# Retention stage: ordering the GpSimd forward rotary pass after the backward state sweep

A Trainium2 kernel in raw Bass, reviewed for correctness before it was run.

## The reference

~~~python
import jax, jax.numpy as jnp
from jax import lax
import numpy as np
D_MODEL = 1024
BATCH = 1
SEQ = 256
DEPTH = 2
DEC_BATCH = 1
DEC_SEQ = 2048
PAST_LEN = 256
GRID_W = 64
HEAD_DIM = 64
N_GROUPS = 4
GROUP_W = D_MODEL // N_GROUPS
A_HEADS = GROUP_W // HEAD_DIM
A_KV = max(1, A_HEADS // 2)
B_HEADS = GROUP_W // HEAD_DIM
C_HEADS = GROUP_W // HEAD_DIM
D_HEADS = GROUP_W // HEAD_DIM
WINDOW = 128
QBLK = 128
NA_ROWS = 8
NA_COLS = 16
NA_QCOLS = 16
NA_KCOLS = 32
NCB = GRID_W // NA_QCOLS
CHUNK = 64
ROPE_BASE = 10000.0
EPS = 1e-6
NEG = -1e30
LB_FLOOR = 1e-30
IN_WIDTHS = (GROUP_W, A_KV * HEAD_DIM, A_KV * HEAD_DIM, GROUP_W,
             GROUP_W, GROUP_W, GROUP_W, GROUP_W,
             GROUP_W, GROUP_W, GROUP_W, GROUP_W,
             GROUP_W, GROUP_W, GROUP_W, GROUP_W, GROUP_W)
IN_WIDTH = sum(IN_WIDTHS)
kernel_name = 'hybrid_diffusion_parallel_heads_step'
def rmsnorm(x, g):
    x32 = x.astype(jnp.float32)
    y = x32 * lax.rsqrt(jnp.mean(x32 * x32, axis=-1, keepdims=True) + EPS)
    return (y * g.astype(jnp.float32)).astype(x.dtype)
def adaln(cvec, w, b):
    m = jax.nn.silu(cvec) @ w + b
    return jnp.split(m, 3, axis=-1)
def rope_2d(x):
    bsz, slen, nh, hd = x.shape
    t = jnp.arange(slen)
    half = hd // 2
    nf = half // 2
    freqs = ROPE_BASE ** (-jnp.arange(nf, dtype=jnp.float32) / nf)
    def rot(xa, pos):
        ang = pos.astype(jnp.float32)[:, None] * freqs[None, :]
        cos = jnp.cos(ang)[None, :, None, :]
        sin = jnp.sin(ang)[None, :, None, :]
        x1, x2 = xa[..., :nf], xa[..., nf:]
        return jnp.concatenate([x1 * cos - x2 * sin, x2 * cos + x1 * sin], axis=-1)
    x32 = x.astype(jnp.float32)
    out = jnp.concatenate([rot(x32[..., :half], t // GRID_W), rot(x32[..., half:], t % GRID_W)], axis=-1)
    return out.astype(x.dtype)
def split_branches(h, w_in):
    bsz, slen = h.shape[:2]
    parts = jnp.split(h @ w_in, np.cumsum(IN_WIDTHS)[:-1].tolist(), axis=-1)
    return [p.reshape(bsz, slen, -1, HEAD_DIM) for p in parts]
def finish(x, outs, gates, w_out, g_post, gate_mod):
    bsz, slen = x.shape[:2]
    mixed = jnp.concatenate(
        [(o.astype(x.dtype) * jax.nn.silu(g)).reshape(bsz, slen, GROUP_W) for o, g in zip(outs, gates)], axis=-1)
    return x + gate_mod * rmsnorm(mixed @ w_out, g_post)
def dense_attn(q, k, v, sink):
    bsz, slen, nh, hd = q.shape
    nkv = k.shape[2]
    grp = nh // nkv
    nb = slen // QBLK
    nk = k.shape[1]
    qb = jnp.moveaxis(q.reshape(bsz, nb, QBLK, nkv, grp, hd), 1, 0)
    def block(qi):
        s = jnp.einsum('bqkgd,bskd->bkgqs', qi, k, preferred_element_type=jnp.float32) * hd ** -0.5
        if sink is not None:
            sk = jnp.broadcast_to(sink.astype(jnp.float32).reshape(1, nkv, grp, 1, 1), s.shape[:-1] + (1,))
            s = jnp.concatenate([s, sk], axis=-1)
        p = jax.nn.softmax(s, axis=-1)[..., :nk].astype(v.dtype)
        return jnp.einsum('bkgqs,bskd->bqkgd', p, v)
    o = lax.map(block, qb)
    return jnp.moveaxis(o, 0, 1).reshape(bsz, slen, nh, hd)
def window_attn(q, k, v, k_ctx, v_ctx, sink):
    bsz, slen, nh, hd = q.shape
    nkv = k.shape[2]
    grp = nh // nkv
    nb = slen // QBLK
    qb = q.reshape(bsz, nb, QBLK, nkv, grp, hd)
    def band(t):
        tp = jnp.pad(t, ((0, 0), (QBLK, QBLK), (0, 0), (0, 0))).reshape(bsz, nb + 2, QBLK, nkv, hd)
        return jnp.concatenate([tp[:, :-2], tp[:, 1:-1], tp[:, 2:]], axis=2)
    kb, vb = band(k), band(v)
    blk = np.arange(nb)[:, None]
    qpos = blk * QBLK + np.arange(QBLK)[None, :]
    kpos = (blk - 1) * QBLK + np.arange(3 * QBLK)[None, :]
    mask = ((kpos[:, None, :] >= 0) & (kpos[:, None, :] < slen)
            & (np.abs(qpos[:, :, None] - kpos[:, None, :]) <= WINDOW))
    scale = hd ** -0.5
    s_loc = jnp.einsum('bnqkgd,bnskd->bnkgqs', qb, kb, preferred_element_type=jnp.float32) * scale
    s_loc = jnp.where(mask[None, :, None, None], s_loc, NEG)
    s_ctx = jnp.einsum('bnqkgd,bskd->bnkgqs', qb, k_ctx, preferred_element_type=jnp.float32) * scale
    sk = jnp.broadcast_to(sink.astype(jnp.float32).reshape(1, 1, nkv, grp, 1, 1), s_loc.shape[:-1] + (1,))
    p = jax.nn.softmax(jnp.concatenate([s_loc, s_ctx, sk], axis=-1), axis=-1).astype(v.dtype)
    nloc = 3 * QBLK
    nctx = k_ctx.shape[1]
    o = (jnp.einsum('bnkgqs,bnskd->bnqkgd', p[..., :nloc], vb)
         + jnp.einsum('bnkgqs,bskd->bnqkgd', p[..., nloc:nloc + nctx], v_ctx))
    return o.reshape(bsz, slen, nh, hd)
def neighborhood_attn(q, k, v, k_ctx, v_ctx, rpb):
    bsz, slen, nh, hd = q.shape
    rows = slen // GRID_W
    wr = min(NA_ROWS, rows)
    r = np.arange(rows)
    row_idx = np.clip(r - wr // 2, 0, rows - wr)[:, None] + np.arange(wr)[None, :]
    kcol0 = np.clip(np.arange(NCB) * NA_QCOLS - (NA_KCOLS - NA_QCOLS) // 2, 0, GRID_W - NA_KCOLS)
    col_idx = kcol0[:, None] + np.arange(NA_KCOLS)[None, :]
    qcol = np.arange(NCB)[:, None] * NA_QCOLS + np.arange(NA_QCOLS)[None, :]
    qws = np.clip(qcol - NA_COLS // 2, 0, GRID_W - NA_COLS)
    col_ok = ((col_idx[:, None, :] >= qws[:, :, None])
              & (col_idx[:, None, :] < qws[:, :, None] + NA_COLS))
    nkeys = wr * NA_KCOLS
    mask = np.broadcast_to(col_ok[:, :, None, :], (NCB, NA_QCOLS, wr, NA_KCOLS)).reshape(NCB, NA_QCOLS, nkeys)
    ri = (row_idx - r[:, None]) + NA_ROWS - 1
    ci = np.clip(col_idx[:, None, :] - qcol[:, :, None], -(NA_COLS - 1), NA_COLS - 1) + NA_COLS - 1
    bias = rpb.astype(jnp.float32)[:, ri[:, None, None, :, None], ci[None, :, :, None, :]]
    bias = jnp.transpose(bias.reshape(nh, rows, NCB, NA_QCOLS, nkeys), (1, 2, 0, 3, 4))
    def gather(t):
        t5 = t.reshape(bsz, rows, GRID_W, nh, hd)
        g = t5[:, row_idx[:, None, :, None], col_idx[None, :, None, :]]
        return g.reshape(bsz, rows, NCB, nkeys, nh, hd)
    kb, vb = gather(k), gather(v)
    qb = q.reshape(bsz, rows, NCB, NA_QCOLS, nh, hd)
    scale = hd ** -0.5
    s_loc = jnp.einsum('brcqhd,brckhd->brchqk', qb, kb, preferred_element_type=jnp.float32) * scale + bias[None]
    s_loc = jnp.where(mask[None, None, :, None], s_loc, NEG)
    s_ctx = jnp.einsum('brcqhd,bshd->brchqs', qb, k_ctx, preferred_element_type=jnp.float32) * scale
    p = jax.nn.softmax(jnp.concatenate([s_loc, s_ctx], axis=-1), axis=-1).astype(v.dtype)
    o = (jnp.einsum('brchqk,brckhd->brcqhd', p[..., :nkeys], vb)
         + jnp.einsum('brchqs,bshd->brcqhd', p[..., nkeys:], v_ctx))
    return o.reshape(bsz, slen, nh, hd)
def _chunks(t, nc):
    bsz, slen, nh, d = t.shape
    return jnp.moveaxis(t.astype(jnp.float32).reshape(bsz, nc, CHUNK, nh, d), 1, 0)
def retention_scan(q, k, v, log_gamma, s0):
    bsz, slen, nh, _ = q.shape
    nc = slen // CHUNK
    lg = log_gamma.astype(jnp.float32)
    idx = jnp.arange(CHUNK, dtype=jnp.float32)
    dist = idx[:, None] - idx[None, :]
    decay = jnp.where(dist >= 0, jnp.exp(jnp.maximum(dist, 0.0)[None] * lg[:, None, None]), 0.0)
    q_decay = jnp.exp((idx[:, None] + 1.0) * lg[None, :])
    k_decay = jnp.exp((CHUNK - 1.0 - idx)[:, None] * lg[None, :])
    chunk_decay = jnp.exp(CHUNK * lg)
    def step(state, inp):
        qc, kc, vc = inp
        scores = jnp.einsum('bqhd,bkhd->bhqk', qc, kc) * decay
        intra = jnp.einsum('bhqk,bkhe->bqhe', scores, vc)
        cross = jnp.einsum('bqhd,bhde->bqhe', qc, state) * q_decay[None, :, :, None]
        new = (state * chunk_decay[None, :, None, None]
               + jnp.einsum('bkhd,bkhe->bhde', kc * k_decay[None, :, :, None], vc))
        return new, intra + cross
    s_fin, o = lax.scan(step, s0.astype(jnp.float32), (_chunks(q, nc), _chunks(k, nc), _chunks(v, nc)))
    return jnp.moveaxis(o, 0, 1).reshape(bsz, slen, nh, v.shape[-1]), s_fin
def hgrn2_scan(q, log_f, k, v, s0):
    bsz, slen, nh, _ = q.shape
    nc = slen // CHUNK
    causal = jnp.tril(jnp.ones((CHUNK, CHUNK), dtype=bool))
    def step(state, inp):
        qc, lfc, kc, vc = inp
        b = jnp.cumsum(lfc, axis=1)
        diff = b[:, :, None] - b[:, None, :]
        w = jnp.where(causal[None, :, :, None, None], jnp.exp(jnp.minimum(diff, 0.0)), 0.0)
        attn = jnp.einsum('bihd,bjhd,bijhd->bhij', qc, kc, w)
        intra = jnp.einsum('bhij,bjhe->bihe', attn, vc)
        cross = jnp.einsum('bihd,bhde->bihe', qc * jnp.exp(b), state)
        b_last = b[:, -1]
        new = (state * jnp.exp(b_last)[..., None]
               + jnp.einsum('bjhd,bjhe->bhde', kc * jnp.exp(b_last[:, None] - b), vc))
        return new, intra + cross
    xs = (_chunks(q, nc), _chunks(log_f, nc), _chunks(k, nc), _chunks(v, nc))
    s_fin, o = lax.scan(step, s0.astype(jnp.float32), xs)
    return jnp.moveaxis(o, 0, 1).reshape(bsz, slen, nh, v.shape[-1]), s_fin
def retention_branch(q, k, v, log_gamma, s0_f, s0_b):
    k = k * HEAD_DIM ** -0.5
    o_f, s_f = retention_scan(q, k, v, log_gamma[0], s0_f)
    o_b, s_b = retention_scan(q[:, ::-1], k[:, ::-1], v[:, ::-1], log_gamma[1], s0_b)
    o = o_f + o_b[:, ::-1]
    mu = jnp.mean(o, axis=-1, keepdims=True)
    var = jnp.mean(jnp.square(o - mu), axis=-1, keepdims=True)
    o = (o - mu) * lax.rsqrt(var + EPS)
    return o, jnp.stack([s_f, s_b], axis=1)
def hgrn2_branch(q, z_f, z_b, v, lb, s0_f, s0_b):
    q = jax.nn.silu(q)
    def forget(z, lbd):
        lbd = jnp.maximum(lbd, LB_FLOOR)
        log_f = jnp.logaddexp(jnp.log(lbd), jnp.log1p(-lbd) + jax.nn.log_sigmoid(z.astype(jnp.float32)))
        return log_f, 1.0 - jnp.exp(log_f)
    lf_f, k_f = forget(z_f, lb[0])
    o_f, s_f = hgrn2_scan(q, lf_f, k_f, v, s0_f)
    lf_b, k_b = forget(z_b[:, ::-1], lb[1])
    o_b, s_b = hgrn2_scan(q[:, ::-1], lf_b, k_b, v[:, ::-1], s0_b)
    o = o_f + o_b[:, ::-1]
    o = o * lax.rsqrt(jnp.mean(o * o, axis=-1, keepdims=True) + EPS)
    return o, jnp.stack([s_f, s_b], axis=1)
def context_layer(x, c_ctx, w_ada_l, b_ada_l, g_pre_l, g_post_l, w_in_l, w_out_l, sink_l, log_gamma_l, lb_l):
    shift, scale, gate = adaln(c_ctx, w_ada_l, b_ada_l)
    h = rmsnorm(x, g_pre_l) * (1.0 + scale) + shift
    aq, ak, av, ag, bq, bk, bv, bg, cq, ck, cv, cg, dq, dzf, dzb, di, dg = split_branches(h, w_in_l)
    bsz = x.shape[0]
    zc = jnp.zeros((bsz, C_HEADS, HEAD_DIM, HEAD_DIM), jnp.float32)
    zd = jnp.zeros((bsz, D_HEADS, HEAD_DIM, HEAD_DIM), jnp.float32)
    o_a = dense_attn(aq, ak, av, sink_l)
    o_b = dense_attn(bq, bk, bv, None)
    o_c, s_c = retention_branch(cq, ck, cv, log_gamma_l, zc, zc)
    o_d, s_d = hgrn2_branch(dq, dzf, dzb, di, lb_l, zd, zd)
    x = finish(x, (o_a, o_b, o_c, o_d), (ag, bg, cg, dg), w_out_l, g_post_l, gate)
    return x, (ak, av, bk, bv, s_c, s_d)
def latent_layer(x, c, ca_k, ca_v, cb_k, cb_v, st_c, st_d, w_ada_l, b_ada_l, g_pre_l, g_post_l,
                 w_in_l, w_out_l, sink_l, rpb_l, log_gamma_l, lb_l):
    shift, scale, gate = [m[:, None, :] for m in adaln(c, w_ada_l, b_ada_l)]
    h = rmsnorm(x, g_pre_l) * (1.0 + scale) + shift
    aq, ak, av, ag, bq, bk, bv, bg, cq, ck, cv, cg, dq, dzf, dzb, di, dg = split_branches(h, w_in_l)
    o_a = window_attn(rope_2d(aq), rope_2d(ak), av, ca_k, ca_v, sink_l)
    o_b = neighborhood_attn(bq, bk, bv, cb_k, cb_v, rpb_l)
    o_c, _ = retention_branch(rope_2d(cq), rope_2d(ck), cv, log_gamma_l, st_c[:, 0], st_c[:, 1])
    o_d, _ = hgrn2_branch(dq, dzf, dzb, di, lb_l, st_d[:, 0], st_d[:, 1])
    return finish(x, (o_a, o_b, o_c, o_d), (ag, bg, cg, dg), w_out_l, g_post_l, gate)
def setup_inputs(seed: int = 0) -> dict:
    key = jax.random.key(seed)
    ks = jax.random.split(key, 20)
    nrm = jax.random.normal
    f32 = jnp.float32
    ret_init = jnp.log(2.0 ** (5.0 + jnp.arange(C_HEADS, dtype=f32)) - 1.0)
    return {
        'x_prompt': nrm(ks[0], (BATCH, SEQ, D_MODEL), f32),
        'x_sample': nrm(ks[1], (DEC_BATCH, DEC_SEQ, D_MODEL), f32),
        'c': nrm(ks[2], (DEC_BATCH, D_MODEL), f32),
        'cache_win_k': nrm(ks[3], (DEC_BATCH, DEPTH, PAST_LEN, A_KV, HEAD_DIM), f32),
        'cache_win_v': nrm(ks[4], (DEC_BATCH, DEPTH, PAST_LEN, A_KV, HEAD_DIM), f32),
        'cache_na_k': nrm(ks[5], (DEC_BATCH, DEPTH, PAST_LEN, B_HEADS, HEAD_DIM), f32),
        'cache_na_v': nrm(ks[6], (DEC_BATCH, DEPTH, PAST_LEN, B_HEADS, HEAD_DIM), f32),
        'state_ret': nrm(ks[7], (DEC_BATCH, DEPTH, 2, C_HEADS, HEAD_DIM, HEAD_DIM), f32),
        'state_hgrn': nrm(ks[8], (DEC_BATCH, DEPTH, 2, D_HEADS, HEAD_DIM, HEAD_DIM), f32),
        'c_ctx': nrm(ks[9], (D_MODEL,), f32),
        'w_ada': nrm(ks[10], (DEPTH, D_MODEL, 3 * D_MODEL), f32) * D_MODEL ** -0.5,
        'b_ada': nrm(ks[11], (DEPTH, 3 * D_MODEL), f32) * 0.02,
        'g_pre': 1.0 + 0.02 * nrm(ks[12], (DEPTH, D_MODEL), f32),
        'g_post': 1.0 + 0.02 * nrm(ks[13], (DEPTH, D_MODEL), f32),
        'w_in': nrm(ks[14], (DEPTH, D_MODEL, IN_WIDTH), f32) * D_MODEL ** -0.5,
        'w_out': nrm(ks[15], (DEPTH, D_MODEL, D_MODEL), f32) * D_MODEL ** -0.5,
        'attn_sink': nrm(ks[16], (DEPTH, A_HEADS), f32) * 0.5,
        'na_rpb': nrm(ks[17], (DEPTH, B_HEADS, 2 * NA_ROWS - 1, 2 * NA_COLS - 1), f32) * 0.1,
        'ret_decay_logit': ret_init[None, None, :] + 0.1 * nrm(ks[18], (DEPTH, 2, C_HEADS), f32),
        'hgrn_lb_logit': nrm(ks[19], (DEPTH, 2, D_HEADS * HEAD_DIM), f32) * 0.5,
    }
def reference(x_prompt, x_sample, c, cache_win_k, cache_win_v, cache_na_k, cache_na_v, state_ret, state_hgrn,
              c_ctx, w_ada, b_ada, g_pre, g_post, w_in, w_out, attn_sink, na_rpb, ret_decay_logit, hgrn_lb_logit):
    p_lb = jax.nn.softmax(hgrn_lb_logit.astype(jnp.float32), axis=0)
    lower_bounds = (jnp.cumsum(p_lb, axis=0) - p_lb[0:1]).reshape(DEPTH, 2, D_HEADS, HEAD_DIM)
    log_gammas = jax.nn.log_sigmoid(ret_decay_logit.astype(jnp.float32))
    x = x_prompt
    win_k, win_v, na_k, na_v, st_ret, st_hgrn = [], [], [], [], [], []
    for l in range(DEPTH):
        x, (ak, av, bk, bv, s_c, s_d) = context_layer(
            x, c_ctx, w_ada[l], b_ada[l], g_pre[l], g_post[l], w_in[l], w_out[l],
            attn_sink[l], log_gammas[l], lower_bounds[l])
        win_k.append(ak)
        win_v.append(av)
        na_k.append(bk)
        na_v.append(bv)
        st_ret.append(s_c)
        st_hgrn.append(s_d)
    y_prompt = x
    new_win_k = jnp.stack(win_k, axis=1)
    new_win_v = jnp.stack(win_v, axis=1)
    new_na_k = jnp.stack(na_k, axis=1)
    new_na_v = jnp.stack(na_v, axis=1)
    new_state_ret = jnp.stack(st_ret, axis=1)
    new_state_hgrn = jnp.stack(st_hgrn, axis=1)
    x = x_sample
    for l in range(DEPTH):
        x = latent_layer(
            x, c, cache_win_k[:, l], cache_win_v[:, l], cache_na_k[:, l], cache_na_v[:, l],
            state_ret[:, l], state_hgrn[:, l], w_ada[l], b_ada[l], g_pre[l], g_post[l], w_in[l], w_out[l],
            attn_sink[l], na_rpb[l], log_gammas[l], lower_bounds[l])
    y_sample = x
    return (y_prompt, y_sample, new_win_k, new_win_v, new_na_k, new_na_v, new_state_ret, new_state_hgrn)
_drawn_inputs = setup_inputs
def setup_inputs(seed=0):
    import zlib
    import numpy as np
    out = dict(_drawn_inputs(seed))
    spreads = {}
    factors = {'state_hgrn': 8.0, 'g_post': 3.558, 'attn_sink': 8.0, 'na_rpb': 8.0}
    for name, (base, spread) in spreads.items():
        noise = np.random.default_rng([zlib.crc32(name.encode()), seed]).standard_normal(out[name].shape)
        drawn = base * np.exp(spread * noise) if base else spread * noise
        out[name] = __import__('jax').numpy.asarray(drawn.astype(out[name].dtype))
    for name, factor in factors.items():
        out[name] = (out[name] * factor).astype(out[name].dtype)
    return out
~~~

## The kernel before

This version failed with a data race:

~~~text
RaceCondition: Single-core race (core 0)
WRITE(ret_x) without proper synchronization with prior op READ(ret_x) which is DVE instruction #1385, but this WRITE is only synchronized with DVE instructions through #1377.
Prior Instruction I-24600 : DVE TensorTensor wait:S[ret_b_step]>=R[DVE_tmp_24597] out=[dt.float32@ret_kd_set:[[512, 128], [1, 256]]] in=[dt.float32@ret_x_set:[[1024, 128], [1, 256]], dt.float32@key_decay_set+4:[[8, 128], [1, 4], [0, 64]]] op=AluOpType.mult  update:S[scan_bk_ready]++1
Current Instruction I-2765 :  PL TensorTensor out=[dt.float32@ret_x_set:[[1024, 128], [1, 512]]] in=[dt.float32@ret_raw_set:[[2048, 128], [1, 512]], dt.float32@ret_rope_t_set:[[256, 128], [0, 8], [1, 64]]] op=AluOpType.mult  update:S[ret_x_step]++1
~~~

Parts that the change does not touch are left out, as marked.

~~~python
from contextlib import ExitStack
import numpy as np
import concourse.bass as bass
from concourse import mybir
F32 = mybir.dt.float32
BF16 = mybir.dt.bfloat16
ALU = mybir.AluOpType
ACT = mybir.ActivationFunctionType
AX_X = mybir.AxisListType.X
P = 128
D_MODEL = 1024
KC = D_MODEL // P
DEPTH = 2
CTX, LAT, PAST = 256, 2048, 256
CT = CTX // P
NT = (CTX + LAT) // P
HD = 64
HEADS = 4
GW = HEADS * HD
IN_W = 4096
GRP = 512
NG = IN_W // GRP
ROW_W = IN_W + 2 * GW
NP = NT // 2
GRID_W = 64
WINDOW = 128
NA_ROWS, NA_COLS = 8, 16
EPS = 1e-6
NEG = -1e30
LB_FLOOR = 1e-30
LN_SPLIT = 2.0 ** -50
LEVELS = 7
SLOTS = LEVELS - 1
AHEAD = 2
KV_AT = 384
SLOT_N = NT + PAST // P
MX, M2, NM, SK, ES, D1, DN, RD = range(8)
ROW_GROUPS = {0: (0, 1, 2), 1: (1, 2, 3, 4), 2: (3, 4, 5, 6), 3: (5, 6, 7)}
ROW_KIND = (0, 1, 1, 2)
COL_KIND = (0, 1, 1, 2)
KEY_COL = (0, 8, 24, 32)
BAND_AT = ([(max(r - 4, 0), max(r - 4, 0) - r + 7) for r in range(8)],
           [(r, 3) for r in range(8)],
           [(min(r + 20, 24) - 20, min(r + 20, 24) - (r + 24) + 7) for r in range(8)])
BAND_W = 15 * 32
BAND_N = 3 * 16 * HEADS * BAND_W
C_AQ, C_AK, C_AV, C_AG = 0, 256, 384, 512
C_BQ, C_BK, C_BV, C_BG = 768, 1024, 1280, 1536
C_CQ, C_CK, C_CV, C_CG = 1792, 2048, 2304, 2560
C_DQ, C_LF, C_DG, C_DI, C_KD = 2816, 3072, 3584, 3840, 4096
# ... lines 51 to 112 left out
AT, TABLE, ROPE = shape_constants()
# ... lines 114 to 123 left out
BAND_LOADS = DEPTH * (9 + 1 + 9)
# ... lines 125 to 135 left out
PROJ_ORDER = {
# ... lines 137 to 141 left out
PROJ_STAGES = ("first", "win", "nei", "rest")
SILU_COLS = {1: GW, 3: GW, 5: GRP, 6: GRP, 7: GW}
STAGING = 3
# ... lines 145 to 167 left out
PIECES = count_pieces()
W_USED = {(l, g): max(PIECES[l, g, t].n for t in range(NT)) + 1 for l in range(DEPTH) for g in range(NG)}
# ... lines 170 to 250 left out
ATT = count_attention(("win", "nei"), {"win": win_near, "nei": nei_near}, {"win": win_preps, "nei": nei_preps},
                      {"win": 48, "nei": 16}, {"win": 32, "nei": 16})
def build(nc, ins, outs):
# ... lines 254 to 256 left out
    rows = nc.dram_tensor("projected", (NT * P, ROW_W), F32, kind="Internal").ap()
    mixed = nc.dram_tensor("mixed", (NT * P, D_MODEL), F32, kind="Internal").ap()
    gate_row = nc.dram_tensor("gate_row", (2, D_MODEL), F32, kind="Internal").ap()
    bands = nc.dram_tensor("bands", (DEPTH * BAND_N,), F32, kind="Internal").ap()
# ... lines 261 to 263 left out
    def sb(stack, name, shape, dt=F32):
        return stack.enter_context(nc.sbuf_tensor(name, shape, dt))
    def sem(name):
        return arena.enter_context(nc.semaphore(name))
# ... lines 268 to 282 left out
    ps = arena.enter_context(nc.psum_tensor("ps", [P, 8, GRP], F32))
    STAGES = 8
# ... lines 285 to 420 left out
    def gate(eng, l, stage):
        settled(eng)
        eng.drain().then_inc(stage_done, 1)
        eng.wait_ge(stage_done, (l * STAGES + stage + 1) * 5)
        settled(eng)
    def settled(eng):
        eng.sem_inc(passed, 1)
    win.stage, nei.stage = WIN, NEI
# ... lines 429 to 439 left out
    SHARED = ("bk_ready", "bkv_done", "bs_ready", "xT_ready", "sb_ready", "kf_ready", "kv_done", "sf_ready",
# ... lines 441 to 444 left out
    for a in (ret, hg):
        (a.bk_ready, a.bkv_done, a.bs_ready, a.xT_ready, a.sb_ready, a.kf_ready, a.kv_done, a.sf_ready,
         a.var_ready, a.r_ready, a.out_ready, a.n_step, a.s_in, a.s_saved, a.ready) = shared
        a.b_in, a.raw_in = pair(f"{a.name}_b_in"), pair(f"{a.name}_raw_in")
# ... lines 449 to 473 left out
    TURN_BANK, OUT_BANK = 6, 7
# ... lines 475 to 514 left out
    def _(sp):
# ... lines 516 to 524 left out
        for l in range(DEPTH):
# ... lines 526 to 609 left out
                        else:
                            load_key(item)
                    for item in plan.preps.get(slot, ()):
                        if item[0] != "q":
                            load_value(item)
                    if slot >= 0 and slot % 2 == 0:
                        load_gate(slot // 2)
                    if slot == 0:
                        load_w(sp, l, 3 if a is win else 5)
                        if a is nei:
                            sp.wait_ge(bias_clear, l + 1)
                            for kind in range(3):
                                load_bias(kind, 0)
                    if slot == NT + 2:
                        load_w(sp, l, 4 if a is win else 6)
                    if a is nei and slot % 2 == 1 and slot > 2 * CT:
                        cb, row = nei_place(slot // 2)
                        if cb % 2 == 0 and row == 1:
                            load_bias(0, cb // 2 + 1)
                        if cb % 2 == 0 and row == 3:
                            load_bias(1, cb // 2 + 1)
                        if cb % 2 == 1 and row == 0:
                            load_bias(2, cb // 2 + 1)
                gate(sp, l, a.stage)
            load_w(sp, l, 7)
            gate(sp, l, REST)
            for a in (ret, hg):
                if a is ret:
                    sp.dma_start(lg[:, :], decay_in[bass.ds(l, 1), :].broadcast_to([P, 2 * HEADS])).then_inc(a.tab_in, 16)
                    for k, name in enumerate(("dist_f", "dist_b", "keep_f", "keep_b", "row_f", "row_b")):
                        sp.dma_start(dtab[:, k], cols(name)).then_inc(a.tab_in, 16)
                    for k, name in enumerate(("col_f", "col_b")):
                        sp.dma_start(dcol[:, k:k + 1], cols(name)).then_inc(a.tab_in, 16)
                else:
                    for k, name in enumerate(("sums_f", "sums_b")):
                        sp.dma_start(sums[:, k].rearrange("p s n -> p (s n)"), cols(name)).then_inc(a.tab_in, 16)
                    sp.dma_start(keep[:, :, :].rearrange("p s n -> p (s n)"), cols("keep")).then_inc(a.tab_in, 16)
                    for k, name in enumerate(("after", "before")):
                        sp.dma_start(past[:, k], cols(name)).then_inc(a.tab_in, 16)
                for d, state in enumerate((a.sf, a.sb)):
                    for g, src in enumerate(state_ap(st_ret if a is ret else st_hgrn, l, d)):
                        sp.dma_start(state[:, 1, g * HD:(g + 1) * HD], src).then_inc(a.s_in, 16)
                def load_back(i, b, c):
                    t = back_tile(i, b)
                    u = l * NT + 2 * i + b
                    v = a.lay(l) * NT + 2 * i + b
                    sp.wait_ge(a.bk_ready, made(1, v - 1))
                    sp.wait_ge(a.bkv_done, made(1, v - 1))
                    settled(sp)
                    if a is ret:
                        sp.dma_start(a.braw[:, b], rows[tok(t), C_CK:C_CK + 2 * GW]).then_inc(a.b_in[b], 16)
                        sp.dma_start(a.rope_b[:, b], rope_in[tok(t), :]).then_inc(a.b_in[b], 16)
                    else:
                        sp.dma_start(a.braw[:, b, 0:GW], rows[tok(t), C_LF + GW:C_LF + 2 * GW]).then_inc(a.b_in[b], 16)
                        sp.dma_start(a.braw[:, b, GW:2 * GW], rows[tok(t), C_DI:C_DI + GW]).then_inc(a.b_in[b], 16)
                        sp.dma_start(a.braw[:, b, 2 * GW:3 * GW], rows[tok(t), C_KD + GW:C_KD + 2 * GW]).then_inc(a.b_in[b], 16)
                backward(sp, load_back)
                with sp.Fori(0, NP) as i:
                    for b in range(2):
                        t = 2 * i + b
                        v = a.lay(l) * NT + t
                        sp.wait_ge(a.kf_ready, made(1, v - 1))
                        if a is ret:
                            sp.wait_ge(a.x_ready, made(1, l * NT + t - 1))
                            settled(sp)
                            sp.dma_start(a.raw[:, b, 0:2 * GW], rows[tok(t), C_CQ:C_CV]).then_inc(a.raw_in[b], 16)
                            sp.dma_start(a.rope_t[:, b], rope_in[tok(t), :]).then_inc(a.raw_in[b], 16)
                        else:
                            sp.wait_ge(a.e_done, made(8, l * NT + t - 1))
                            settled(sp)
                            sp.dma_start(a.raw[:, b, 0:3 * GW], rows[tok(t), C_DQ:C_DG]).then_inc(a.raw_in[b], 16)
                            sp.dma_start(a.raw[:, b, 5 * GW:7 * GW], rows[tok(t), C_KD:C_KD + 2 * GW]).then_inc(a.raw_in[b], 16)
                        if a is ret:
                            sp.wait_ge(a.out_ready, made(1, v - 1))
                        else:
                            sp.wait_ge(a.gated, made(1, l * NT + t - 1))
                        sp.wait_ge(a.kv_done, made(1, v - 1))
                        settled(sp)
                        if a is ret:
                            sp.dma_start(a.raw[:, b, 2 * GW:4 * GW], rows[tok(t), C_CV:C_CV + 2 * GW]).then_inc(a.val_in[b], 16)
                        else:
                            sp.dma_start(a.raw[:, b, 3 * GW:5 * GW], rows[tok(t), C_DG:C_DG + 2 * GW]).then_inc(a.val_in[b], 16)
                gate(sp, l, a.stage)
            sp.dma_start(wo_sb[:, :, :], w_out[bass.ds(l, 1)].rearrange("a (k p) n -> p (a k) n", p=P)
                         ).then_inc(wo_in, 16)
            for c in range(2):
                sp.dma_start(gp_sb[:, c], gate_row[c:c + 1, :].broadcast_to([P, D_MODEL])).then_inc(wo_in, 16)
            with sp.Fori(0, NP) as i:
                for b in range(2):
                    t = 2 * i + b
                    sp.wait_ge(mx_turned, made(1, l * NT + t - 1))
                    sp.dma_start(mx_t[:, b], mixed[tok(t), :]).then_inc(mx_in[b], 16)
                    sp.wait_ge(y_ready, made(1, l * NT + t - 1))
                    sp.dma_start(xo_t[:, b], x_all[tok(t), :] if l == 0 else streams[l, tok(t), :]
                                 ).then_inc(xo_in[b], 16)
            gate(sp, l, OUTPUT)
    @block.gpsimd
    def _(pool):
        pool.sem_inc(ret.x_ready, AHEAD)
        pool.wait_ge(neg_ready, 1)
        pool.dma_start(bands.rearrange("(p n) -> p n", p=P), neg_t[:, :]).then_inc(band_clear, 16)
        pool.wait_ge(band_clear, 16)
        for l in range(DEPTH):
            for ck, col in enumerate((0, 16, 48)):
                at = KEY_COL[COL_KIND.index(ck)]
                first = [min(max(col + c - 8, 0), GRID_W - NA_COLS) for c in range(16)]
                runs = [(c, 1) for c in range(16)] if ck != 1 else [(0, 16)]
                if ck == 0:
                    runs = [(c, 1) for c in range(8)] + [(8, 8)]
                if ck == 2:
                    runs = [(0, 8)] + [(c, 1) for c in range(8, 16)]
                for c, n in runs:
                    rel = first[c] - (col + c) + 15
                    dst = bass.AP(tensor=bands.tensor, offset=l * BAND_N + (ck * 16 + c) * HEADS * BAND_W + first[c] - at,
                                  ap=[[HEADS * BAND_W + 1, n], [32, HEADS * 15], [1, NA_COLS]])
                    pool.dma_start(dst, rpb_in[l, :, rel:rel + NA_COLS].unsqueeze(0).broadcast_to([n, HEADS * 15, NA_COLS])
                                   ).then_inc(band_in, 16)
        for l in range(DEPTH):
            pool.wait_ge(mod_ready, l + 1)
            for c in range(2):
                pool.dma_start(gate_row[c, :].rearrange("(k p) -> p k", p=P), mod[:, 2 * KC:3 * KC, c]
                               ).then_inc(gate_out, 16)
            pool.wait_ge(gate_out, 32 * (l + 1))
            if l == 0:
                pool.wait_ge(band_in, 16 * BAND_LOADS)
            gate(pool, l, MODULATE)
            def store_piece(g, t):
                p = PIECES[l, g, t]
                piece_out(pool, p)
                if g < 7:
                    pool.dma_start(rows[tok(t), g * GRP:(g + 1) * GRP], row_t[:, p.slot]).then_inc(row_stored[p.slot], 16)
                else:
                    pool.dma_start(rows[tok(t), C_DG:C_DG + GRP], row_t[:, p.slot]).then_inc(row_stored[p.slot], 16)
                if g == 6:
                    pool.dma_start(rows[tok(t), C_KD:C_KD + GRP], kd_t[:, p.bounds % 2]).then_inc(kd_stored[p.bounds % 2], 16)
            def all_stored(g, t):
                p = PIECES[l, g, t]
                for n in range(p.n - STAGING + 1, p.n + 1):
                    pool.wait_ge(row_stored[PIECES[n].slot], PIECES[n].stored)
            for g, t in PROJ_ORDER["first"]:
                store_piece(g, t)
            all_stored(*PROJ_ORDER["first"][-1])
            for dst, at, n in ((out_wk, C_AK, P), (out_wv, C_AV, P)):
                pool.dma_start(dst[l], rows[0:CTX, at:at + n]).then_inc(kv_saved, 16)
            pool.wait_ge(kv_saved, 64 * l + 32)
            gate(pool, l, PROJECT)
            for a in (win, nei):
                plan = ATT[l, a.name]
                if a is nei:
                    for kind in range(3):
                        last = nc.gpsimd.memset(nei.bias[kind][:, :, :], NEG)
                    last.then_inc(bias_clear, 1)
                def store_out(tau):
                    pool.wait_ge(out_ready, plan.tile + tau + 1)
                    pool.dma_start(tok_rows(mixed, a, tau, a.col, GW, D_MODEL), a.out_t[:, tau % 2]
                                   ).then_inc(mixed_stored[tau % 2], 16)
                for slot in range(1, 2 * NT + 1):
                    store_piece(*PROJ_ORDER[a.name][slot - 1])
                    if slot % 2 == 1 and slot >= 3:
                        store_out((slot - 3) // 2)
                store_out(NT - 1)
                all_stored(*PROJ_ORDER[a.name][-1])
                if a is win:
                    for dst, at, n in ((out_nk, C_BK, GW), (out_nv, C_BV, GW)):
                        pool.dma_start(dst[l], rows[0:CTX, at:at + n]).then_inc(kv_saved, 16)
                    pool.wait_ge(kv_saved, 64 * l + 64)
                for b in range(2):
                    pool.wait_ge(mixed_stored[b], 16 * ((plan.tile + NT) // 2))
                gate(pool, l, a.stage)
            for g, t in PROJ_ORDER["rest"]:
                store_piece(g, t)
            all_stored(*PROJ_ORDER["rest"][-1])
            for b in range(2):
                pool.wait_ge(kd_stored[b], 16 * (NT // 2) * (l + 1))
            gate(pool, l, REST)
            def rope_ret(i, b, c):
                u = l * NT + 2 * i + b
                steps = Steps(pool, ret.x_step, u * 3)
                x, src, tab = ret.x[:, b], ret.raw[:, b, 0:2 * GW], ret.rope_t[:, b]
                pool.wait_ge(ret.raw_in[b], 32 * (l * NP + i + 1))
                pool.wait_ge(ret.turned, made(1, u - 1))
                pool.wait_ge(ret.kf_ready, made(1, ret.lay(l) * NT + 2 * i + b - 1))
                steps.wait()
                pool.wait_ge(ret.x_ready, made(1, u))
                settled(pool)
                steps.mark(nc.gpsimd.tensor_tensor(x.rearrange("p (h n) -> p h n", n=HD), src.rearrange("p (h n) -> p h n", n=HD),
                                                   tab[:, 0:HD].unsqueeze(1).broadcast_to([P, 2 * HEADS, HD]), ALU.mult))
                for s in range(2):
                    other = src.rearrange("p (h f s n) -> p h f s n", f=2, s=2, n=HD // 4)[:, :, :, 1 - s, :]
                    y = ret.tmp[:, :].rearrange("p (h f s n) -> p h f s n", f=2, s=2, n=HD // 4)[:, :, :, s, :]
                    sin = tab[:, HD:2 * HD].rearrange("p (f s n) -> p f s n", f=2, s=2)[:, :, s, :].unsqueeze(1)
                    steps.mark(nc.gpsimd.tensor_tensor(y, other, sin.broadcast_to([P, 2 * HEADS, 2, HD // 4]), ALU.mult))
                steps.wait()
                nc.gpsimd.tensor_tensor(x, x, ret.tmp[:, :], ALU.add).then_inc(ret.x_ready, 1)
            def store_ret(i, b, c):
                pool.wait_ge(ret.out_ready, made(1, ret.lay(l) * NT + 2 * i + b + 1))
                settled(pool)
                pool.dma_start(mixed[tok(2 * i + b), ret.col:ret.col + GW], ret.out_t[:, b]).then_inc(ret.stored[b], 16)
            for a in (ret, hg):
                if a is ret:
                    tiles(pool, rope_ret, store_ret)
                else:
                    with pool.Fori(0, NP) as i:
                        for b in range(2):
                            t = 2 * i + b
                            pool.wait_ge(a.out_ready, made(1, a.lay(l) * NT + t + 1))
                            settled(pool)
                            pool.dma_start(mixed[tok(t), a.col:a.col + GW], a.out_t[:, b]).then_inc(a.stored[b], 16)
                pool.wait_ge(a.sf_ready, made(1, (a.lay(l) + 1) * NT))
                pool.wait_ge(a.bs_ready, made(1, (a.lay(l) + 1) * NT))
                settled(pool)
                for d, state in enumerate((a.sf, a.sb)):
                    for g, dst in enumerate(state_ap(out_ret if a is ret else out_hgrn, l, d)):
                        pool.dma_start(dst, state[:, 0, g * HD:(g + 1) * HD]).then_inc(a.s_saved, 16)
                for b in range(2):
                    pool.wait_ge(a.stored[b], 16 * NP * (a.lay(l) + 1))
                pool.wait_ge(a.s_saved, 64 * (a.lay(l) + 1))
                settled(pool)
                gate(pool, l, a.stage)
            with pool.Fori(0, NP) as i:
                for b in range(2):
                    t = 2 * i + b
                    pool.wait_ge(y_ready, made(1, l * NT + t + 1))
                    settled(pool)
                    pool.dma_start(streams[bass.ds(l + 1, 1), tok(t), :].rearrange("a p n -> p (a n)"), y_t[:, b]
                                   ).then_inc(y_stored[b], 16)
            for b in range(2):
                pool.wait_ge(y_stored[b], 16 * (l + 1) * NP)
            settled(pool)
            gate(pool, l, OUTPUT)
    @block.tensor
    def _(pe):
        pe.wait_ge(consts_in, 48)
        pe.sem_inc(mx_turned, AHEAD)
        pe.sem_inc(y_done, AHEAD)
        for name in (ret.bkv_done, ret.kv_done):
            pe.sem_inc(name, AHEAD)
        for name in (ret.turned, ret.p_done, ret.o_done, hg.x_ready, hg.f_turned):
            pe.sem_inc(name, AHEAD)
        for name in (hg.p_done, hg.o_done):
            pe.sem_inc(name, AHEAD * HEADS)
        pe.sem_inc(hg.e_done, AHEAD * 8)
        pe.wait_ge(setup, SETUP_DVE)
        for l in range(DEPTH):
            for n in range(KC):
                pe.wait_ge(wa_in[n % 2], 16 * (l * (KC // 2) + n // 2 + 1))
                for j in range(3):
                    at = 3 * n + j
                    for k in range(KC):
                        last = nc.tensor.matmul(ps[:, 0, 2 * at:2 * at + 2], wa[:, n % 2, k, j * P:(j + 1) * P],
                                                cond[:, k, :], start=(k == 0), stop=(k == KC - 1))
                last.then_inc(wa_used, 1)
            gate(pe, l, MODULATE)
            def project(stage):
                for g, t in PROJ_ORDER[stage]:
                    p = PIECES[l, g, t]
                    if t == 0:
                        pe.wait_ge(w_loaded[g % 2], w_in_count(l, g))
                    if stage == "first" and g == 0:
                        pe.wait_ge(h_act, l * NT + t + 1)
                        pe.wait_ge(h_dve, l * NT + t + 1)
                    if p.n >= 2:
                        piece_out(pe, PIECES[p.n - 2])
                    for k in range(KC):
                        mm = nc.tensor.matmul(ps[:, p.bank, :], hT[:, k, t * P:(t + 1) * P], w_sb[:, g % 2, k, :],
                                              start=(k == 0), stop=(k == KC - 1))
                        if k == KC - 1:
                            mm.then_inc(proj_done, 1)
                        yield
            def turn_x(t):
                b = t % 2
                pe.wait_ge(x_normed, l * NT + t + 1)
                need(pe, h_act, l * NT + t - 1)
                need(pe, h_dve, l * NT + t - 1)
                for k in range(KC):
                    last = nc.tensor.transpose(ps[:, 2 + 2 * b + k // 4, (k % 4) * P:(k % 4 + 1) * P],
                                               xt[:, b, k * P:(k + 1) * P], ident[:, :])
                last.then_inc(x_turned, 1)
            dense = project("first")
            turn_x(0)
            turn_x(1)
            for n in range(2 * NT):
                for _ in range(KC):
                    next(dense)
                if n + 2 < NT:
                    turn_x(n + 2)
            gate(pe, l, PROJECT)
            for a in (win, nei):
                plan = ATT[l, a.name]
                dense = project(a.name)
                def fill(n):
                    for _ in range(n):
                        next(dense)
                def prep(slot):
                    use = plan.use["prep", slot]
                    taken(pe, use.before)
                    at = 0
                    for item in plan.preps[slot]:
                        if item[0] == "q":
                            b = item[1] % 2
                            if a is win:
                                pe.wait_ge(q_rot, l * NT + item[1] + 1)
                            else:
                                pe.wait_ge(q_in[b], plan.query_in[item[1]])
                            src, n = (a.q_rope if a is win else a.q_raw)[:, b], 2
                        else:
                            k = plan.key_at[item]
                            if a is win:
                                pe.wait_ge(k_rot, l * SLOT_N + k + 1)
                            else:
                                pe.wait_ge(k_in[k % 4], plan.key_in[item])
                            src, n = (a.k_rope if a is win else a.k_raw)[:, k % 4], a.k_w // P
                        for i in range(n):
                            last = nc.tensor.transpose(ps[:, TURN_BANK, at * P:(at + 1) * P], src[:, i * P:(i + 1) * P], ident[:, :])
                            at += 1
                    last.then_inc(turned_in, 1)
                def keys_of(tau, p, hp):
                    half = slice(hp * HD, (hp + 1) * HD)
                    if a is win:
                        if tau < CT:
                            return None, a.kT[half, 0:CTX]
                        near = win_tiles(tau)
                        return a.kT[half, near[0] * P:(near[-1] + 1) * P], a.kT[half, NT * P:SLOT_N * P]
                    if tau < CT:
                        return None, a.kT_own[half, p, :]
                    groups = ROW_GROUPS[nei_place(tau)[1]]
                    return a.kT[half, p, groups[0] * P:(groups[-1] + 1) * P], a.kT_past[half, p, :]
                def values_of(tau, h):
                    at = slice(h * HD, (h + 1) * HD)
                    if a is win:
                        at = slice(h // 2 * HD, (h // 2 + 1) * HD)
                        near = [] if tau < CT else win_tiles(tau)
                        return [a.v[:, t, at] for t in near] + [a.v[:, t + (NT if tau >= CT else 0), at] for t in range(CT)]
                    if tau < CT:
                        return [a.v_own[:, t, at] for t in range(CT)]
                    return [a.v[:, g, at] for g in ROW_GROUPS[nei_place(tau)[1]]] + [a.v_past[:, t, at] for t in range(CT)]
                def scores(u):
                    tau, p = divmod(u, 2)
                    if p == 0:
                        taken(pe, plan.use["prep", max(slot for slot, items in plan.preps.items() if items and slot < u)])
                    need(pe, e_ready, plan.unit + u)
                    n = plan.near(tau) * P
                    for part in range(2):
                        for hp in range(2):
                            q, s = a.qT[hp * HD:(hp + 1) * HD, tau % 2, p, :], scores_of(hp)
                            k = keys_of(tau, p, hp)[part]
                            if part == 0:
                                if n:
                                    nc.tensor.matmul(s[:, 0:n], q, k, start=True, stop=True)
                                continue
                            for c in range(0, CTX, P) if n % GRP else (0,):
                                w = P if n % GRP else CTX
                                last = nc.tensor.matmul(s[:, n + c:n + c + w], q, k[:, c:c + w], start=True, stop=True)
                    last.then_inc(scored, 1)
                def turn(u, f):
                    use = plan.use["t", u, f]
                    if f == 0:
                        pe.wait_ge(e_ready, plan.unit + u + 1)
                    taken(pe, use.before)
                    for i, (hp, c) in enumerate(fills_of(plan.near(u // 2) + CT)[f]):
                        last = nc.tensor.transpose(ps[:, TURN_BANK, i * P:(i + 1) * P], a.e[:, u % 2, hp, c * P:(c + 1) * P], ident[:, :])
                    last.then_inc(turned_in, 1)
                def weigh(u, f):
                    tau, p = divmod(u, 2)
                    n = plan.near(tau) + CT
                    if f == 0 and p == 0:
                        need(pe, out_ready, plan.tile + tau)
                        if a is nei:
                            if tau >= CT:
                                for g in ROW_GROUPS[nei_place(tau)[1]]:
                                    pe.wait_ge(v_ring[g], 16 * (4 * l + nei_place(tau)[0] + 1))
                            pe.wait_ge(v_fixed, 64 * (l + 1))
                    taken(pe, plan.use["t", u, f])
                    for i, (hp, c) in enumerate(fills_of(n)[f]):
                        h = head_of(a, p, hp)
                        last = nc.tensor.matmul(ps[:, OUT_BANK, h * HD:(h + 1) * HD], a.pT[:, f, i * P:(i + 1) * P],
                                                values_of(tau, h)[c], start=(c == 0), stop=(c == n - 1))
                    last.then_inc(weighed, 1)
                for slot in (-2, -1):
                    if plan.preps.get(slot):
                        prep(slot)
                for slot in range(2 * NT + 1):
                    if slot < 2 * NT:
                        scores(slot)
                        fill(1)
                        if plan.preps.get(slot):
                            prep(slot)
                        fill(2)
                    n = len(fills_of(plan.near((slot - 1) // 2) + CT)) if slot else 0
                    more = slot < 2 * NT
                    if n > 0:
                        turn(slot - 1, 0)
                    fill(2 * more)
                    if n > 1:
                        turn(slot - 1, 1)
                    if n > 0:
                        weigh(slot - 1, 0)
                    fill(more)
                    if n > 2:
                        turn(slot - 1, 2)
                    if n > 1:
# ... lines 1011 to 1024 left out
            def back_ret(i, b, c):
                u = l * NT + 2 * i + b
                v = ret.lay(l) * NT + 2 * i + b
                pe.wait_ge(ret.bk_ready, made(1, v + 1))
                pe.wait_ge(ret.bs_ready, made(1, v - 1))
                outer(ret.kd[:, b], ret.braw[:, b, GW:2 * GW], b, b).then_inc(ret.bkv_done, 1)
            backward(pe, back_ret)
# ... lines 1032 to 1077 left out
            def back_hg(i, b, c):
                u = l * NT + 2 * i + b
                v = hg.lay(l) * NT + 2 * i + b
                pe.wait_ge(hg.b_in[b], 48 * (l * NP + i + 1))
                pe.wait_ge(hg.bs_ready, made(1, v - 1))
                sums_to_end(hg, hg.braw[:, b, 0:GW], 1, b).then_inc(hg.turned, 1)
                pe.wait_ge(hg.bk_ready, made(1, v + 1))
# ... lines 1085 to 1105 left out
            def products_hg(i, b, c):
                u = l * NT + 2 * i + b
                v = hg.lay(l) * NT + 2 * i + b
                def weights(h):
# ... lines 1110 to 1113 left out
                    pe.wait_ge(hg.p_ready, made(HEADS, u) + h - 1)
                    settled(pe)
                    for blk in range(2):
                        at = slice(blk * 64, (blk + 1) * 64)
# ... lines 1118 to 1146 left out
                for h in range(HEADS + 1):
                    if h < HEADS:
                        weights(h)
                    if h > 0:
                        weigh(h - 1)
            pe.wait_ge(hg.bs_ready, made(1, (hg.lay(l) + 1) * NT))
            settled(pe)
            tiles(pe, turn_hg, products_hg)
            gate(pe, l, HGRN)
# ... lines 1156 to 1178 left out
    def _(act):
# ... lines 1180 to 1191 left out
        for l in range(DEPTH):
# ... lines 1193 to 1311 left out
            def state_at(a, i, b, u, v):
                act.wait_ge(a.o_done, made(HEADS if a is hg else 1, u - 1))
                settled(act)
                nc.scalar.activation(a.sb_at[:, b, :], a.sb_all[:, bass.ds(2 * i + b, 1), :].rearrange("p a n -> p (a n)"),
                                     ACT.Copy).then_inc(a.sb_ready, 1)
# ... lines 1317 to 1346 left out
            def decay_back(i, b, c):
                u = l * NT + 2 * i + b
                v = hg.lay(l) * NT + 2 * i + b
                act.wait_ge(hg.turned, u + 1)
                act.wait_ge(hg.bs_ready, made(1, v - 1))
                nc.scalar.activation(hg.ed[:, b], ps[:, b, 0:GW + 2], ACT.Exp).then_inc(hg.ready, 1)
            backward(act, decay_back)
# ... lines 1354 to 1403 left out
    def _(dve):
        dve.sem_inc(mT_dve, AHEAD)
        dve.sem_inc(y_ready, AHEAD)
        for name in (ret.bk_ready, ret.bs_ready, ret.kf_ready, ret.sf_ready, ret.var_ready, ret.out_ready):
            dve.sem_inc(name, AHEAD)
        for name in (ret.qd_ready, ret.p_ready):
# ... lines 1410 to 1441 left out
        for l in range(DEPTH):
# ... lines 1443 to 1641 left out
            def begin_states(a):
# ... lines 1643 to 1646 left out
                dve.wait_ge(a.s_in, 64 * (a.lay(l) + 1))
                settled(dve)
            def back_state(a, steps, i, b, c, bank, decay):
                steps.wait()
                dve.wait_ge(a.bs_ready, made(1, a.lay(l) * NT + 2 * i + b))
                settled(dve)
                steps.mark(nc.vector.tensor_copy(a.sb_all[:, bass.ds(back_tile(i, b), 1), :].rearrange("p a n -> p (a n)"),
                                                 a.sb[:, c, :]))
                dve.wait_ge(a.bkv_done, made(1, a.lay(l) * NT + 2 * i + b + 1))
                steps.wait()
                for g in range(2):
                    at = slice(g * HD, (g + 1) * HD)
                    last = nc.vector.scalar_tensor_tensor(a.sb[:, c, at], a.sb[:, c, at], decay(g),
                                                          ps[:, bank, KV_AT + g * HD:KV_AT + (g + 1) * HD], ALU.mult, ALU.add)
                last.then_inc(a.bs_ready, 1)
            def forward_state(a, u, v, c, decay):
                dve.wait_ge(a.kv_done, made(1, v + 1))
# ... lines 1664 to 1730 left out
            def rest_ret(i, b, c):
# ... lines 1732 to 1763 left out
                nc.vector.reduce_sum(st[:, 1], heads_of(ret.o_sq[:, b]), AX_X).then_inc(ret.var_ready, 1)
                settled(dve)
            tiles(dve, keys_ret, rest_ret)
            scaled_ret(NP - 1, 1)
# ... lines 1768 to 1862 left out
SETUP_LB, SETUP_DVE = 3, 12
def kernel(**inputs):
# ... lines 1865 to 1886 left out
    ins = [nc.dram_tensor(f"in_{k}", v.shape, F32, kind="ExternalInput").ap() for k, v in arrays.items()]
# ... lines 1888 to 1890 left out
    outs = [nc.dram_tensor(f"out_{k}", s, F32, kind="ExternalOutput").ap() for k, s in shapes.items()]
# ... lines 1892 to 1899 left out
~~~

## The change

In the retention stage GpSimd applies the forward rotary embedding into `ret.x`, the same buffer that the Vector engine uses for rotated keys in the backward sweep. The change makes GpSimd wait, once per layer, until all `NT` backward states are done before it enters `tiles(pool, rope_ret, store_ret)`. The forward pass then starts only after every backward read of `ret.x`, as the HGRN stage already does on the Tensor engine with the same `bs_ready` wait.

~~~diff
--- before.py
+++ after.py
@@ -806,8 +806,10 @@
                 settled(pool)
                 pool.dma_start(mixed[tok(2 * i + b), ret.col:ret.col + GW], ret.out_t[:, b]).then_inc(ret.stored[b], 16)
             for a in (ret, hg):
                 if a is ret:
+                    pool.wait_ge(ret.bs_ready, made(1, (ret.lay(l) + 1) * NT))
+                    settled(pool)
                     tiles(pool, rope_ret, store_ret)
                 else:
                     with pool.Fori(0, NP) as i:
                         for b in range(2):
~~~

## The check

The check is the build for the chip, then a run in the instruction-level simulator with its race detector on. The run must end, and the outputs must be finite and agree with the reference within bounds. The ways it can end:

A. it passes
B. a data race: two accesses to the same memory (SBUF, PSUM or DRAM) that nothing orders, a PSUM bank conflict among them
C. a semaphore race: a wait that different increments can meet, or an increment or clear that is not ordered with a wait and can change what the wait sees
D. deadlock or hang: instructions wait on each other for ever, whether the build finds the cycle, the simulator stops, or the run times out
E. NaN or inf turns up in an output or on the way
F. wrong values: finite, but they differ from the reference by more than the check allows
G. a read of memory that was never written or still holds another tile's data, or an access out of bounds
H. the build refuses the kernel: no space, an operand or instruction that the hardware rules do not allow, or a check of the builder such as low-precision accumulation
I. the chip stops the program with an error

## The review, before the run

**The reported race.** The old wait chain into GpSimd ran through SP. The last `load_back` waits for `bk_ready` at `made(1, v - 1)`, so with v = 17 only tiles 0..15 are covered. Each backward tile appears to cost eight DVE instructions (five for the keys, three in `back_state`). Instruction #1377 would then be tile 15 and #1385 tile 16, slot b = 0.

The new wait asks for all 18 states. Each `bs_ready` increment follows `dve.wait_ge(a.bkv_done, ...)`, and PE raises `bkv_done` only after `bk_ready` for that tile. Every backward read of `ret.x` therefore precedes the forward write. Any backward use of `ret.tmp` is covered too.

**Can the new wait be met?** Only DVE raises `bs_ready`. The value matches the later GpSimd wait before the states are saved. The visible backward code on SP, PE and DVE needs nothing from GpSimd's forward pass. `bs_ready` is shared with HGRN, but a gate separates the stages, so it cannot overshoot. Safe.

**`ret.x`, `ret.tmp`, `raw` and `rope_t` in the forward pass.**
- `rope_ret` waits `turned` at u-1 and `kf_ready` at v-1 before rewriting a slot.
- It waits `x_ready` at u before reusing `tmp`.
- The final add follows `steps.wait()`, so `x_ready` also means `raw` has been read, and SP reloads `raw` only after that.
- `raw_in` counts 32 per slot and trip, which matches two DMAs.
- Readers downstream of `x_ready` now inherit the whole backward sweep.

**Build rules and numerics.** The previous version built and reached `rope_ret`. The change adds only a wait and a `settled`.

**Least trusted place: GpSimd's program order inside `tiles(pool, rope_ret, store_ret)`.** The earlier run stopped at the first forward write, so no `store_ret` wait has been exercised in this arrangement. `store_ret` for tile t blocks on `ret.out_ready` at `made(1, v + 1)`, which is tile t's own output.

On DVE the code is `tiles(dve, keys_ret, rest_ret)` followed by `scaled_ret(NP - 1, 1)`. `rest_ret` ends with the variance sum that raises `var_ready`. The output needs the reciprocal root that comes after it, so `scaled_ret` should be what raises `out_ready`. Only tile 17 is scaled after the loop, so the scaling lags by one: `scaled_ret` for tile t runs inside `rest_ret` for tile t+1.

`tiles` takes two functions where `backward` takes one, which suggests the first leads the second by one tile. The orders are then:
- DVE: keys 0, keys 1, rest 0, keys 2, rest 1 (with scaled 0), ...
- GpSimd: rope 0, rope 1, store 0, rope 2, store 1, ...

Store 0 needs scaled 0, which sits in rest 1 behind keys 2. Keys 2 reads `ret.x` and must wait for `x_ready` of tile 2. That increment comes from rope 2, which is behind store 0 on GpSimd.

With the bias of `AHEAD = 2`, `out_ready` stays at 2 while store 0 wants 3. `x_ready` stays at 4 while keys 2 wants 5. Neither can move.

A different lead does not help. The same schedule on both engines puts a `rope_ret` between two successive stores and a `keys_ret` between two successive `rest_ret` calls. The cycle opens only if the scaling sits ahead of the `x_ready` wait in an unpipelined `keys_ret`, or if the hidden helper orders the calls otherwise. A GpSimd that only stored, as in the HGRN branch, could not form this cycle.

SP does not break it. It loads `raw` for tile 2 before waiting for `out_ready` of tile 0, so rope 2 has its data but GpSimd never reaches it.

**Other doubt.** ACT's `state_at` shows no `bs_ready` wait of its own. It relies on hidden code or on the `x_ready` chain, which the change restores.

Chances: A 29%, B 11%, C 2%, D 53%, E 1%, F 2%, G 1%, H 1%, I 0%.

Forecast: D

## The result

The version deadlocked.

~~~text
DeadlockException: Deadlock detected!
simulate(): machine quiescent with 5 timeline(s) still parked — deadlock:
  core 0 I-18338: parked on SemWait { wait: SyncWait { sync_type: semaphore, id: 212, ant_name: Some("ret_turned"), wait_mode: sem_ge_imm, wait_value: Some(5), wait_reg: None }, receive_overhead_ns: 4 }
  core 0 I-24764: parked on SemWait { wait: SyncWait { sync_type: semaphore, id: 216, ant_name: Some("ret_x_ready"), wait_mode: sem_ge_imm, wait_value: Some(5), wait_reg: None }, receive_overhead_ns: 11 }
  core 0 I-2784: parked on SemWait { wait: SyncWait { sync_type: semaphore, id: 198, ant_name: Some("scan_out_ready"), wait_mode: sem_ge_imm, wait_value: Some(3), wait_reg: None }, receive_overhead_ns: 8 }
  core 0 I-30382: parked on SemWait { wait: SyncWait { sync_type: semaphore, id: 198, ant_name: Some("scan_out_ready"), wait_mode: sem_ge_reg, wait_value: None, wait_reg: Some("SP_tmp_732") }, receive_overhead_ns: 0 }
  core 0 I-8420: parked on SemWait { wait: SyncWait { sync_type: semaphore, id: 216, ant_name: Some("ret_x_ready"), wait_mode: sem_ge_imm, wait_value: Some(5), wait_reg: None }, receive_overhead_ns: 12 }
  Core 0: PL waits for DVE, DVE waits for PL.
  The program has branches, so an instruction said to be still to come may never run.
  Core 0: PL is stuck at I-2784 (EventSemaphore, just before kernel.py:807): scan_out_ready (Sem198) is 2 and must be >= 3. DVE I-24771 (TensorTensor, kernel.py:1683) would add 1, but comes 4 instructions after I-24764, where DVE is stuck; 23 more instructions would add to it.
  Core 0: DVE is stuck at I-24764 (EventSemaphore, just before kernel.py:1730): ret_x_ready (Sem216) is 4 and must be >= 5. PL I-2796 (TensorTensor, kernel.py:803) would add 1, but comes 8 instructions after I-2784, where PL is stuck; 9 more instructions would add to it.
  Core 0: ACT is stuck at I-18338 (EventSemaphore, just before kernel.py:1341): ret_turned (Sem212) is 4 and must be >= 5. PE I-8424 (Matmult, kernel.py:1040) would add 1, but comes 4 instructions after I-8420, where PE is stuck; 9 more instructions would add to it.
  Core 0: PE is stuck at I-8420 (EventSemaphore, just before kernel.py:1040): ret_x_ready (Sem216) is 4 and must be >= 5. PL I-2796 (TensorTensor, kernel.py:803) would add 1, but comes 8 instructions after I-2784, where PL is stuck; 9 more instructions would add to it.
[cut]
~~~

## The repair

A later version passed the same check. Against the failing version:

~~~diff
--- before.py
+++ after.py
@@ -795,27 +795,33 @@
                 steps.mark(nc.gpsimd.tensor_tensor(x.rearrange("p (h n) -> p h n", n=HD), src.rearrange("p (h n) -> p h n", n=HD),
                                                    tab[:, 0:HD].unsqueeze(1).broadcast_to([P, 2 * HEADS, HD]), ALU.mult))
                 for s in range(2):
                     other = src.rearrange("p (h f s n) -> p h f s n", f=2, s=2, n=HD // 4)[:, :, :, 1 - s, :]
                     y = ret.tmp[:, :].rearrange("p (h f s n) -> p h f s n", f=2, s=2, n=HD // 4)[:, :, :, s, :]
                     sin = tab[:, HD:2 * HD].rearrange("p (f s n) -> p f s n", f=2, s=2)[:, :, s, :].unsqueeze(1)
                     steps.mark(nc.gpsimd.tensor_tensor(y, other, sin.broadcast_to([P, 2 * HEADS, 2, HD // 4]), ALU.mult))
                 steps.wait()
                 nc.gpsimd.tensor_tensor(x, x, ret.tmp[:, :], ALU.add).then_inc(ret.x_ready, 1)
-            def store_ret(i, b, c):
+            def store_out(i, b):
                 pool.wait_ge(ret.out_ready, made(1, ret.lay(l) * NT + 2 * i + b + 1))
                 settled(pool)
                 pool.dma_start(mixed[tok(2 * i + b), ret.col:ret.col + GW], ret.out_t[:, b]).then_inc(ret.stored[b], 16)
+            def store_ret(i, b, c):
+                if b == 1:
+                    store_out(i, 0)
+                elif not (isinstance(i, int) and i == 0):
+                    store_out(i - 1, 1)
             for a in (ret, hg):
                 if a is ret:
                     pool.wait_ge(ret.bs_ready, made(1, (ret.lay(l) + 1) * NT))
                     settled(pool)
                     tiles(pool, rope_ret, store_ret)
+                    store_out(NP - 1, 1)
                 else:
                     with pool.Fori(0, NP) as i:
                         for b in range(2):
                             t = 2 * i + b
                             pool.wait_ge(a.out_ready, made(1, a.lay(l) * NT + t + 1))
                             settled(pool)
                             pool.dma_start(mixed[tok(t), a.col:a.col + GW], a.out_t[:, b]).then_inc(a.stored[b], 16)
                 pool.wait_ge(a.sf_ready, made(1, (a.lay(l) + 1) * NT))
                 pool.wait_ge(a.bs_ready, made(1, (a.lay(l) + 1) * NT))
~~~

## Which parts matter

Each of these was run through the same check:

- the repair without its part at lines 813 to 813 (from `else:`) of the failing version: deadlocked, as before

## Why

**The fault.** GpSimd stores each retention output one step too early for the order in which the Vector engine produces it. The faulty call is `tiles(pool, rope_ret, store_ret)`. Its `store_ret` blocks on the current tile with `pool.wait_ge(ret.out_ready, made(1, ret.lay(l) * NT + 2 * i + b + 1))`. The Vector engine finishes outputs one tile late, as `scaled_ret(NP - 1, 1)` after `tiles(dve, keys_ret, rest_ret)` shows: one tile is left over when the loop ends.

**Counting.** Both semaphores start at `AHEAD`, which is 2. `made` is not printed, but the reported values fit its argument plus 2 when the per-tile count is 1.

- `ret_x_ready` is 4, so GpSimd has finished two forward rotations, tiles 0 and 1.
- `scan_out_ready` is 2, so no output is finished. The wait for 3 is the store of tile 0.
- The Vector engine waits for `ret_x_ready` to reach 5, which is the rotation of tile 2.

**Code order.** On GpSimd the store wait I-2784 comes first. I-2796, the `ALU.add` that raises `ret.x_ready`, comes 8 instructions later. On the Vector engine the wait I-24764 comes first. I-24771, which would raise `scan_out_ready`, comes 4 instructions later.

GpSimd therefore waits for an increment that sits behind the Vector engine's wait, and the Vector engine waits for one that sits behind GpSimd's wait. Neither can move.

The other three engines follow from this. PE also wants `ret_x_ready` at 5, and ACT wants `ret_turned`, which PE would raise. SP wants `scan_out_ready`. Its wait `made(1, v - 1)` first exceeds 2 at v = 2.

**The role of the change.** The added wait on `ret.bs_ready` was met, since two rotations ran after it. The passing version keeps it. The store order is the same in the version before, where the race report ended the run earlier. The change removed the race and exposed this cycle.

**The repair.** The body of the old `store_ret` becomes `store_out`, and the new `store_ret` stores the previous tile. With b == 1 it calls `store_out(i, 0)`. With b == 0 it calls `store_out(i - 1, 1)`, and does nothing for the first tile. If the rotation leads by one tile, as the counts indicate, GpSimd now runs rotation t + 2 before it waits for output t. That rotation is the one the Vector engine needs to get there.

`store_out(NP - 1, 1)` after the loop stores the tile left over. The total stays at 18: nine stores from b == 1, eight from b == 0 and one at the end. What breaks the reported cycle is the new order; every output is still stored behind its own `out_ready` wait.

**The part run.** The repair without `store_out(NP - 1, 1)` still deadlocked. Its message is not printed. By count, `ret.stored[1]` would end layer 0 at 128, while `pool.wait_ge(a.stored[b], 16 * NP * (a.lay(l) + 1))` asks for 144. The last call is therefore needed, though probably against a different hang from the first.

**Not settled.** No run drops the shifted `store_ret` while keeping the final call. The bodies of `tiles`, `keys_ret` and `scaled_ret` are left out, so where `scaled_ret` is called is inferred from the report and from the trailing call.

## On a chip

A chip should hang here too, though that was not run: the Trainium skill's "Trainium Architecture — The Big Picture" says engines run their own instruction streams and synchronise only through semaphores, and both increments lie behind blocked waits in the code. Its "Debugging Trainium Hangs" lists unsatisfiable semaphore waits as a cause of hangs, reported as `NRT_TIMEOUT` or status 1204.

## The review in hindsight

The forecast was D and it was right. The review looked past the two added lines and asked what GpSimd would reach next, noting that the store wait had never been exercised. The deciding step was to read `scaled_ret(NP - 1, 1)` after the loop as a one-tile lag, and then to write both engines' orders side by side.

The sentence "Store 0 needs scaled 0, which sits in rest 1 behind keys 2" gives one half of the cycle, and the two sentences after it give the other. The predicted values, `out_ready` at 2 wanting 3 and `x_ready` at 4 wanting 5, are the ones in the report. The argument that a different lead would not help holds on paper if both engines follow the same schedule: until the rotations run out, a rotation sits between two successive stores, just as a `keys_ret` sits between two `rest_ret` calls. No other lead was run.

The count of eight Vector instructions per backward tile, used to explain the earlier race, fits the gap from #1377 to #1385 and the three instructions printed in `back_state`; the five for the keys are in code left out. The forecast did not rest on it.

## What to carry to other kernels

When one engine both feeds a pipeline and drains it, write its program order next to that of the engine it feeds, and check that no drain of tile t stands in front of a feed the other engine needs before it can finish tile t. A call that finishes one leftover tile after a loop suggests that the output lags; if the consumer also feeds that loop, check that its waits lag too and that the leftover tile is drained after the loop. When a change lifts an earlier failure, review the code that could not run until then, because the added lines may be sound while the next wait hangs.
